# A change to a kernel

A Trainium2 kernel in raw Bass. Each change is traced through the code before it is run; then its result is given, and at the end why.

## The inputs

From the reference program:

~~~python
D_MODEL = 2048
BATCH = 1
SEQ = 512
DEPTH = 1
SGU_WIDTH = D_MODEL
SGU_GROUPS = 8
SGU_GROUP_DIM = SGU_WIDTH // SGU_GROUPS
SGU_CHUNK = 128
GLA_HEADS = 4
GLA_KEY_WIDTH = D_MODEL // 2
GLA_VALUE_WIDTH = D_MODEL
GLA_HEAD_K = GLA_KEY_WIDTH // GLA_HEADS
GLA_HEAD_V = GLA_VALUE_WIDTH // GLA_HEADS
GLA_GATE_RANK = 16
GLA_GATE_TEMP = 16.0
GLA_CHUNK = 64
PEER_HEADS = 8
PEER_N_KEYS = 128
PEER_N_EXPERTS = PEER_N_KEYS * PEER_N_KEYS
PEER_QUERY_DIM = 256
PEER_HALF = PEER_QUERY_DIM // 2
PEER_TOPK = 16
PEER_TOKEN_BLOCK = 64
EPS = 1e-6
IN_SPLIT_SIZES = (SGU_WIDTH, SGU_WIDTH,
                  GLA_KEY_WIDTH, GLA_KEY_WIDTH,
                  GLA_VALUE_WIDTH, GLA_VALUE_WIDTH,
                  GLA_GATE_RANK,
                  D_MODEL, D_MODEL)
IN_WIDTH = sum(IN_SPLIT_SIZES)
kernel_name = "hybrid_sgu_gla_peer_block"
_drawn_inputs = setup_inputs
def setup_inputs(seed: int = 0) -> dict:
    key = jax.random.key(seed)
    ks = jax.random.split(key, 20)
    f32 = jnp.float32
    L, D = DEPTH, D_MODEL
    def nrm(k, shape, scale):
        return jax.random.normal(k, shape, f32) * scale
    return {
        "x": jax.random.normal(ks[0], (BATCH, SEQ, D), f32),
        "g_mix": 1.0 + nrm(ks[1], (L, D), 0.02),
        "w_in": nrm(ks[2], (L, D, IN_WIDTH), D ** -0.5),
        "w_s": nrm(ks[3], (L, SGU_GROUPS, SGU_CHUNK, SGU_CHUNK), SGU_CHUNK ** -0.5),
        "b_s": 1.0 + nrm(ks[4], (L, SGU_GROUPS, SGU_CHUNK), 0.02),
        "ln_v_g": 1.0 + nrm(ks[5], (L, SGU_WIDTH), 0.02),
        "ln_v_b": nrm(ks[6], (L, SGU_WIDTH), 0.02),
        "w_alpha_up": nrm(ks[7], (L, GLA_GATE_RANK, GLA_KEY_WIDTH), GLA_GATE_RANK ** -0.5),
        "b_alpha": nrm(ks[8], (L, GLA_KEY_WIDTH), 0.02),
        "gla_norm_g": 1.0 + nrm(ks[9], (L, GLA_HEAD_V), 0.02),
        "w_branch_a": nrm(ks[10], (L, SGU_WIDTH, D), SGU_WIDTH ** -0.5),
        "w_branch_b": nrm(ks[11], (L, GLA_VALUE_WIDTH, D), GLA_VALUE_WIDTH ** -0.5),
        "w_out": nrm(ks[12], (L, D, D), D ** -0.5),
        "g_ffn": 1.0 + nrm(ks[13], (L, D), 0.02),
        "w_query": nrm(ks[14], (L, D, PEER_HEADS * PEER_QUERY_DIM), D ** -0.5),
        "sub_keys": nrm(ks[15], (L, PEER_HEADS, 2, PEER_N_KEYS, PEER_HALF), PEER_HALF ** -0.5),
        "expert_u": nrm(ks[16], (L, PEER_N_EXPERTS, D), D ** -0.5),
        "expert_v": nrm(ks[17], (L, PEER_N_EXPERTS, D), D ** -0.5),
        "g_final": 1.0 + nrm(ks[18], (D,), 0.02),
    }
def setup_inputs(seed=0):
    import zlib
    import numpy as np
    out = dict(_drawn_inputs(seed))
    spreads = {}
    factors = {'g_mix': 3.481,
     'b_s': 8.0,
     'ln_v_g': 8.0,
     'ln_v_b': 8.0,
     'b_alpha': 8.0,
     'gla_norm_g': 8.0,
     'g_ffn': 8.0,
     'w_query': 6.018,
     'sub_keys': 6.024,
     'expert_u': 6.629,
     'expert_v': 5.993,
     'g_final': 2.841}
    for name, (base, spread) in spreads.items():
        noise = np.random.default_rng([zlib.crc32(name.encode()), seed]).standard_normal(out[name].shape)
        drawn = base * np.exp(spread * noise) if base else spread * noise
        out[name] = __import__('jax').numpy.asarray(drawn.astype(out[name].dtype))
    for name, factor in factors.items():
        out[name] = (out[name] * factor).astype(out[name].dtype)
    return out
~~~

## The kernel

This version passes the check below. Parts that the changes do not touch are left out, as marked.

~~~python
from contextlib import ExitStack, contextmanager
import concourse.bass as bass
from concourse import mybir
F32 = mybir.dt.float32
F32R = mybir.dt.float32r
U32 = mybir.dt.uint32
BF16 = mybir.dt.bfloat16
ALU = mybir.AluOpType
ACT = mybir.ActivationFunctionType
AX_X = mybir.AxisListType.X
P = 128
T = 512
D = 2048
TT = T // P
KT = D // P
BW = 512
NB = D // BW
HEADS = 4
DK, DV = 256, 512
DT = DK // P
CHUNK = 64
NCH = T // CHUNK
GROUPS = 8
RANK = 16
# ... lines 25 to 29 left out
EPS = 1e-6
GATE_TEMP = 16.0
LOWEST = -3.4e38
WTOK = 8
STAGE_TOK = 64
# ... lines 35 to 41 stand in the diff
        self.base, self.k, self.total = start, 0, 0
    def next(self, by=1):
        self.k += by
        self.total += by
        return self.base + self.k
    def now(self, off=0):
        return self.base + (self.k + off)
def positions():
    unit, acc, evac, found = 0, 0, [1] * 4, {}
    for name, units, accs, reads in (
            ("alow", 1, 0, (1, 0, 0, 0)), ("v", KT, 3 * NB, (NB,) * 4), ("gates", 2 * KT, 0, (KT, KT, 0, 0)),
            ("spatial", KT, 0, (KT // 2, KT // 2, 0, 0)),
            ("attention", 12 * HEADS, 6 * HEADS, (3 * HEADS,) * 4),
# ... lines 55 to 59 left out
        found[name] = {"unit": unit, "acc": acc, "evac": list(evac)}
        unit, acc, evac = unit + units, acc + accs, [e + r for e, r in zip(evac, reads)]
    assert unit == N_UNITS
    return found
AT = positions()
@contextmanager
def repeat(eng, n, *counts):
    with eng.Fori(0, n) as i:
        starts = [(c.base, c.k, c.total) for c, _ in counts]
        for c, per in counts:
            c.base, c.k = i * per + (c.base + c.k), 0
        yield i
        for (c, per), (_, _, total) in zip(counts, starts):
            assert c.total - total == per, (c.total - total, per)
    for (c, per), (base, k, total) in zip(counts, starts):
        c.base, c.k, c.total = base + (k + n * per), 0, total + n * per
def program(nc, x, weights, g_mix, g_ffn, g_final, w_s_t, b_s, ln_g, ln_b, w_up, b_alpha, norm_g,
            keys_t, out):
    with ExitStack() as ctx:
        place = [nc.sbuf_base + 31 & ~31]
        def at(name, shape, dtype, offset):
            return nc.alloc_sbuf_tensor_at(name, shape, dtype, offset=offset)
        def room(kilobytes):
            start = place[0]
            place[0] += int(kilobytes * 1024)
            return start
        x_high = at("x_high", [P, KT, T], F32R, room(32))
        x_low = at("x_low", [P, KT, T], F32R, room(32))
# ... lines 88 to 115 left out
        balpha = c("balpha", [P, HEADS * DT])
# ... lines 117 to 125 left out
        head_inv = c("head_inv", [P, TT])
        var = c("var", [P, TT])
        var_root = c("var_root", [P, TT])
        var_inv = c("var_inv", [P, TT])
        bn = c("bn", [P, TT, NB, 6])
# ... lines 131 to 137 stand in the diff
        lng = c("lng", [P, D])
        lnb = c("lnb", [P, D])
        bs = c("bs", [P, GROUPS, P])
        ws = c("ws", [P, GROUPS, P])
        vstage = c("vstage", [P, TT, 2 * P])
        ws_stage = c("ws_stage", [P, P])
        sgu_act = c("sgu_act", [P, 2, T])
        sgu_sum = c("sgu_sum", [P, T])
        c = Region(kept, end)
# ... lines 147 to 157 stand in the diff
        merged = c("merged", [P, KT, T])
        gate_in = c("gate_in", [P, 2, T])
        gate_mul = c("gate_mul", [P, T])
        c = Region(region_c, end)
        skeys = c("skeys", [P, 2 * PH, KEYS])
        q_t = c("q_t", [P, 2, T])
        scores = c("scores", [P, 2, T])
# ... lines 165 to 175 left out
        act_out = at("act_out", [P, 2, T], F32, end - 4096)
# ... lines 177 to 184 left out
        idx1_t = c("idx1_t", [P, T])
        idx2_t = c("idx2_t", [P, T])
        gate_rest = c("gate_rest", [P, T])
        gate_rest2 = c("gate_rest2", [P, T])
        gate_parts = c("gate_parts", [P, 3, T], BF16)
# ... lines 190 to 194 left out
        act_in = at("act_in", [P, 2, EG, T], F32, region_b)
        gates_in = at("gates_in", [P, 2, EG, T], F32, region_b + 16 * 1024)
        a_high = at("a_high", [P, 2, EG, T], F32R, region_c)
        a_low = at("a_low", [P, 2, EG, T], F32R, region_c + 16 * 1024)
        gfin = at("gfin", [P, D], F32, region_c + 32 * 1024)
        assert region_c + 40 * 1024 <= end - 4096
        bank = [ctx.enter_context(nc.psum_tensor(f"bank{b}", [P, BW], F32)) for b in range(8)]
        gates_dram = nc.dram_tensor("gates_dram", (2 * KT, P, T), F32).ap()
        act_dram = nc.dram_tensor("act_dram", (ETILES, P, T), F32).ap()
        retrieved_dram = nc.dram_tensor("retrieved_dram", (ETILES, P, T), F32).ap()
        def sem(name):
            return ctx.enter_context(nc.semaphore(name))
# ... lines 207 to 211 left out
        evac = [sem(f"evac{b}") for b in range(4)]
# ... lines 213 to 231 left out
        sgu_done = sem("sgu_done")
        gates_out = [sem("gates_out0"), sem("gates_out1")]
        wup_staged = sem("wup_staged")
        z_done = sem("z_done")
        soft_done = sem("soft_done")
# ... lines 237 to 242 stand in the diff
        att_kept = sem("att_kept")
        state_mm = sem("state_mm")
        state_done = sem("state_done")
        o_mm = sem("o_mm")
        o_done = sem("o_done")
# ... lines 248 to 273 left out
        def _(sp):
            for t in range(TT):
                sp.dma_start(xa[:, t, :], x[t * P:(t + 1) * P, :]).then_inc(x_in[t], 16)
            unit = Count()
            for u in range(3):
                n = unit.next()
# ... lines 280 to 282 left out
            with repeat(sp, (N_UNITS - 3) // 2, (unit, 2)) as i:
                for slot in (1, 0):
                    n = unit.next()
                    sp.wait_ge(low_done, n - 2)
                    src = weights[bass.ds(i * 2 + (4 - slot), 1)].rearrange("a p n -> (a p) n")
                    sp.dma_start(raw[:, slot, :], src).then_inc(raw_in[slot], 16)
        @block.gpsimd
        def _(pool):
            step = Count()
            def then(ins):
                ins.then_inc(pool_step, 1)
                pool.wait_ge(pool_step, step.next())
            nc.gpsimd.iota(iota[:], pattern=[[1, KEYS]], base=0, channel_multiplier=0,
                           allow_small_or_imprecise_dtypes=True)
            nc.gpsimd.iota(iota16[:], pattern=[[1, TOPK]], base=0, channel_multiplier=0,
                           allow_small_or_imprecise_dtypes=True)
            then(nc.gpsimd.memset(ident[:], 0.0))
            nc.gpsimd.affine_select(out=ident[:], in_=ident[:], compare_op=ALU.not_equal, fill=1.0, base=0,
                                    pattern=[[-1, P]], channel_multiplier=1).then_inc(const_made, 1)
            then(nc.gpsimd.memset(scan_keep[:], 1.0))
            nc.gpsimd.memset(scan_keep[:].rearrange("p (n c) -> p n c", c=CHUNK)[:, :, 0:1], 0.0)
# ... lines 304 to 312 stand in the diff
                                    channel_multiplier=-1).then_inc(const_made, 1)
            unit = Count()
            def low_part(slot):
                pool.wait_ge(high_done, unit.next())
# ... lines 317 to 319 left out
            with repeat(pool, (N_UNITS - 1) // 2, (unit, 2)):
# ... lines 321 to 323 left out
        def _(act):
            step = Count()
            unit, slot = Count(), 0
            slot_in = [Count(), Count()]
            turns = Count()
            def then(ins):
                ins.then_inc(act_step, 1)
                act.wait_ge(act_step, step.next())
            def high_part(first=False):
                nonlocal slot
                n = unit.next()
                if not first:
# ... lines 336 to 339 left out
            def units(n):
                return [(unit, n), (slot_in[0], 8 * n), (slot_in[1], 8 * n)]
# ... lines 342 to 346 left out
            def square_sum(t, part, start, stop):
                nc.scalar.activation(xb[:, t, start:stop], xa[:, t, start:stop], ACT.Square,
                                     accum_out=squares[:, part, t:t + 1]).then_inc(sq_done, 1)
            for b in range(4):
# ... lines 351 to 357 stand in the diff
            for t in range(TT):
                act.wait_ge(x_in[t], 16)
                square_sum(t, 0, 0, D - BW)
                square_sum(t, 1, D - BW, D)
            act.wait_ge(ms_done, 1)
            nc.scalar.activation(norm_root[:], norm_ms[:], ACT.Sqrt).then_inc(root_done, 1)
            high_part(first=True)
            high_part(first=True)
            act.wait_ge(const_in, 16 * N_CONST)
            high_turned(lambda k: gmix[:, k:k + 1])
            act.wait_ge(unit_done, 1)
            nc.scalar.activation(alow_t[0:RANK, :], bank[0][0:RANK, :], ACT.Copy).then_inc(evac[0], 1)
            high_part()
            start = AT["v"]
            acc, done = Count(start["acc"]), Count(start["unit"])
            with repeat(act, NB, *units(4), (acc, 3), (done, 4)) as nb:
                for kg in range(4):
                    now = done.next()
                    if kg == 3:
                        for t in range(TT):
                            if t < TT - 1:
                                act.wait_ge(acc_done, acc.next())
                            else:
                                act.wait_ge(unit_done, now)
                            nc.scalar.activation(xa[:, t, bass.ds(nb * BW, BW)], bank[t][:],
# ... lines 383 to 387 left out
            done = Count(start["unit"])
            read = [Count(start["evac"][j]) for j in range(2)]
            stored = [Count(), Count()]
            def gate_unit(j, index, first):
                high_part()
                act.wait_ge(unit_done, done.next())
                if not first:
                    act.wait_ge(gates_out[j], stored[j].now())
                nc.scalar.activation(sgu_act[:, j, :], bank[j][:], ACT.Sigmoid).then_inc(evac[j], 1)
                act.wait_ge(evac[j], read[j].next())
                stored[j].next(16)
                dst = gates_dram[index] if isinstance(index, int) else gates_dram[
                    bass.ds(index, 1)].rearrange("a p n -> (a p) n")
# ... lines 401 to 403 left out
            with repeat(act, KT - 1, *units(2), (done, 2), (read[0], 1), (read[1], 1), (stored[0], 16),
# ... lines 405 to 407 left out
            for j in range(2):
                act.wait_ge(gates_out[j], stored[j].now())
            done, used = Count(AT["spatial"]["unit"]), Count()
            def u_unit(j, first):
                high_part()
                act.wait_ge(unit_done, done.next())
                if not first:
                    act.wait_ge(sgu_done, used.next())
                nc.scalar.activation(sgu_act[:, j, :], bank[j][:], ACT.Gelu).then_inc(evac[j], 1)
            for j in range(2):
                u_unit(j, True)
            with repeat(act, KT // 2 - 1, *units(2), (done, 2), (used, 2)):
                for j in range(2):
                    u_unit(j, False)
            start = AT["attention"]
            done, acc = Count(start["unit"]), Count(start["acc"])
            heads, silu_used, tiles = Count(), Count(-2), Count()
# ... lines 425 to 430 stand in the diff
                for dt in range(DT):
                    bias = balpha[:, bass.ds(h * DT + dt, 1)]
                    tmp = k_inv[:, dt, :]
                    then(nc.scalar.activation(tmp, bank[6 + dt][:], ACT.Abs, bias=bias))
                for dt in range(DT):
                    tmp = k_inv[:, dt, :]
                    ins = nc.scalar.activation(tmp, tmp, ACT.Exp, scale=-1.0)
                then(ins)
                for dt in range(DT):
                    tmp = k_inv[:, dt, :]
# ... lines 441 to 444 left out
                act.wait_ge(cum_done, head)
                nc.scalar.activation(q_dec[:], k_end[:], ACT.Exp, scale=1.0 / GATE_TEMP)
                nc.scalar.activation(k_inv[:], k_end[:], ACT.Exp,
# ... lines 448 to 450 left out
                now = done.next()
                for t in range(TT):
                    if t < TT - 1:
                        act.wait_ge(acc_done, acc.next())
                    else:
                        act.wait_ge(unit_done, now)
                    nc.scalar.activation(vals[:, t, :], bank[t][:], ACT.Copy).then_inc(evac[t], 1)
# ... lines 458 to 463 left out
                act.wait_ge(ke_turned, head)
                for dt in range(DT):
                    ins = nc.scalar.activation(
                        k_end_t[:, :, dt * P:(dt + 1) * P],
# ... lines 468 to 471 left out
                def o_tile(t):
                    o = bank[5 - t % 2]
                    act.wait_ge(o_mm, tiles.next())
                    nc.scalar.activation(silu_out[:, 0, :], o[:], ACT.Square,
                                         accum_out=head_squares[:, t:t + 1])
                    nc.scalar.activation(xb[:, t, bass.ds(h * DV, DV)], o[:], ACT.Copy).then_inc(o_done, 1)
                    act.wait_ge(o_done, tiles.now())
# ... lines 479 to 487 stand in the diff
                now = done.next()
                def silu(t):
                    if t < TT - 1:
                        act.wait_ge(acc_done, acc.next())
                    else:
                        act.wait_ge(unit_done, now)
                    if t >= 2:
                        act.wait_ge(y_done, silu_used.now(t + 1))
                    nc.scalar.activation(silu_out[:, t % 2, :], bank[t][:], ACT.Silu).then_inc(evac[t], 1)
                o_tile(3)
                act.wait_ge(head_ms_done, head)
# ... lines 499 to 503 left out
            act.wait_ge(sgu_done, KT)
# ... lines 505 to 507 left out
            def load_gate(index, slot, wait):
                if wait:
                    act.wait_ge(evac[slot], read[slot].next())
                src = gates_dram[index] if isinstance(index, int) else gates_dram[
                    bass.ds(index, 1)].rearrange("a p n -> (a p) n")
                act.dma_start(gate_in[:, slot, :], src).then_inc(gate_loaded[slot], 16)
            act.wait_ge(y_done, HEADS * TT)
# ... lines 515 to 518 left out
            read = [Count(AT["merge_spatial"]["evac"][j]) for j in range(2)]
            with repeat(act, KT // 2, *units(2), (read[0], 1), (read[1], 1)) as i:
# ... lines 521 to 524 left out
            with repeat(act, KT // 2 - 1, *units(2), (read[0], 1), (read[1], 1)) as i:
# ... lines 526 to 535 left out
            with repeat(act, 2 * (NB - 1), *units(2)):
# ... lines 537 to 549 left out
            done, scans, used = Count(AT["query"]["unit"]), Count(), Count()
            def query_head(first):
# ... lines 552 to 555 left out
                for p in range(2):
                    act.wait_ge(scored, scans.next())
                    if not first:
# ... lines 559 to 561 left out
            with repeat(act, PH - 1, *units(2), (done, 2), (scans, 2), (used, 2)):
                query_head(False)
            start = AT["experts"]
            done = Count(start["unit"])
            read = [Count(start["evac"][j]) for j in range(2)]
            stored = [Count(), Count()]
            steps = Count(1)
            def expert_unit(j, index, first=False):
                high_part()
                act.wait_ge(unit_done, done.next())
                if not first:
                    act.wait_ge(act_stored[j], stored[j].now())
                nc.scalar.activation(act_out[:, j, :], bank[j][:], ACT.Gelu).then_inc(evac[j], 1)
                act.wait_ge(evac[j], read[j].next())
                stored[j].next(16)
                dst = act_dram[index] if isinstance(index, int) else act_dram[
                    bass.ds(index, 1)].rearrange("a p n -> (a p) n")
                act.dma_start(dst, act_out[:, j, :]).then_inc(act_stored[j], 16)
            def experts(n):
                return [*units(n), (done, n), (read[0], n // 2), (read[1], n // 2), (stored[0], 8 * n),
                        (stored[1], 8 * n)]
            def gate_step(j, token):
                act.wait_ge(step_mm, steps.next())
                for half in range(2):
                    where = stage[:, :, bass.ds(token + 4 * half, 4)] if not isinstance(
                        token, int) else stage[:, :, token + 4 * half:token + 4 * half + 4]
                    ins = nc.scalar.activation(
                        where.rearrange("p i t -> p t i"),
                        bank[4 + 2 * j + half][:].rearrange("p (t i) -> p t i", i=P), ACT.Copy)
                ins.then_inc(step_out, 1)
            def pairs(n, index, then_do=None):
                with repeat(act, n, *experts(2)) as i:
# ... lines 594 to 606 left out
            def stage_units(s, first=False, last=False):
                index = s * STAGE_UNITS + LEAD
                if not first:
                    act.wait_ge(stage_out, kept_stages.now())
# ... lines 611 to 615 left out
                act.wait_ge(step_out, steps.now(1))
                index = index + STAGE_TOK // WTOK
                for n in range(STAGE_UNITS - STAGE_TOK // WTOK):
# ... lines 619 to 624 left out
                    elif last:
                        if n == PIECES:
                            act.wait_ge(stage_out, kept_stages.now())
# ... lines 628 to 631 left out
            def load_pair(group, slot):
                for dram, tile in ((act_dram, act_in), (retrieved_dram, gates_in)):
                    src = dram[group * EG:(group + 1) * EG] if isinstance(group, int) else dram[
                        bass.ds(group * EG, EG)]
# ... lines 636 to 642 left out
            n_stages = T // STAGE_TOK
            stage_units(0, first=True)
            with repeat(act, n_stages - 2, *experts(STAGE_UNITS), (steps, STAGE_TOK // WTOK),
# ... lines 646 to 660 left out
            for j in range(2):
                act.wait_ge(act_stored[j], stored[j].now())
# ... lines 663 to 666 left out
            with repeat(act, n_groups // 2 - 2, *units(8), (products, 2), (lows, 2)) as i:
# ... lines 668 to 691 left out
        def _(dve):
            step = Count()
            turns, xh = Count(), Count()
            def then(ins):
                ins.then_inc(dve_step, 1)
                dve.wait_ge(dve_step, step.next())
            def norm_rows(k):
                dve.wait_ge(sq_done, 2 * TT * (k + 1))
                then(nc.vector.tensor_tensor(squares_sum[:], squares[:, 0, :], squares[:, 1, :], ALU.add))
                nc.vector.tensor_scalar(norm_ms[:], squares_sum[:], 1.0 / D, EPS, ALU.mult,
# ... lines 702 to 704 left out
                for t in range(TT):
                    nc.vector.tensor_scalar(xb[:, t, :], xa[:, t, :], norm_inv[:, t:t + 1], None,
                                            ALU.mult).then_inc(normed, 1)
            def low_turned(gain):
                for k in range(KT):
                    dve.wait_ge(xh_done, xh.next())
                    nc.vector.scalar_tensor_tensor(
                        out=x_low[:, k, :], in0=bank[4 + k % 4][:], scalar=gain(k),
                        in1=x_high[:, k, :].bitcast(F32), op0=ALU.mult, op1=ALU.subtract).then_inc(xl_done, 1)
            norm_rows(0)
            low_turned(lambda k: gmix[:, k:k + 1])
            read = [Count(AT["v"]["evac"][t]) for t in range(TT)]
            with repeat(dve, NB, (step, 1), *[(read[t], 1) for t in range(TT)]) as nb:
                for t in range(TT):
                    dve.wait_ge(evac[t], read[t].next())
                    ins = nc.vector.bn_stats(bn[:, t, bass.ds(nb, 1), :].rearrange("p a s -> p (a s)"),
                                             xa[:, t, bass.ds(nb * BW, BW)])
# ... lines 722 to 728 left out
            for t in range(TT):
                ins = nc.vector.tensor_scalar(xa[:, t, :], xa[:, t, :], mean_var[:, t, 0:1], var_inv[:, t:t + 1],
                                              ALU.subtract, ALU.mult)
            then(ins)
            read = [Count(AT["spatial"]["evac"][j]) for j in range(2)]
            mixes, products = Count(), Count()
            dve.wait_ge(const_made, 2)
            def over_tokens(ap, n):
                return ap.unsqueeze(1).to_broadcast([P, TT, n])
            with repeat(dve, GROUPS, (mixes, 2), (products, 2), (read[0], 1), (read[1], 1), (step, 3)) as g:
                nc.vector.tensor_copy(ws_stage[:], ws[:, bass.ds(g, 1), :].rearrange("p a t -> p (a t)"))
                then(nc.vector.tensor_tensor(vstage[:], xa[:, :, bass.ds(g * (2 * P), 2 * P)],
                                             over_tokens(lng[:, bass.ds(g * (2 * P), 2 * P)], 2 * P), ALU.mult))
                nc.vector.tensor_tensor(vstage[:], vstage[:],
                                        over_tokens(lnb[:, bass.ds(g * (2 * P), 2 * P)], 2 * P),
                                        ALU.add).then_inc(vstage_done, 1)
                for j in range(2):
                    dve.wait_ge(mixed, mixes.next())
                    then(nc.vector.tensor_tensor(
                        sgu_sum[:].rearrange("p (t c) -> p t c", c=P),
                        bank[4 + j][:].rearrange("p (t c) -> p t c", c=P),
                        bs[:, bass.ds(g, 1), :].to_broadcast([P, TT, P]), ALU.add))
                    dve.wait_ge(evac[j], read[j].next())
                    nc.vector.tensor_tensor(
                        xa[:, :, bass.ds(g * (2 * P) + j * P, P)],
                        sgu_sum[:].rearrange("p (t c) -> p t c", c=P),
                        sgu_act[:, j, :].rearrange("p (t c) -> p t c", c=P), ALU.mult).then_inc(sgu_done, 1)
                    dve.wait_ge(sgu_done, products.next())
            nc.vector.memset(att_t[:], 0.0)
            start = AT["attention"]
# ... lines 759 to 769 stand in the diff
                                                  0.0, ALU.add, ALU.min)
                then(ins)
                then(nc.vector.tensor_tensor(q_dec[:], q_dec[:], k_inv[:], ALU.subtract))
                for dt in range(DT):
                    ins = nc.vector.tensor_tensor_scan(k_end[:, dt, :], scan_keep[:], q_dec[:, dt, :], 0.0,
# ... lines 775 to 781 stand in the diff
                for dt in range(DT):
                    dve.wait_ge(unit_done, done.next())
                    read[dt].next()
                    nc.vector.tensor_tensor(k_inv[:, dt, :], bank[dt][:], k_inv[:, dt, :],
                                            ALU.mult).then_inc(evac[dt], 1)
                    dve.wait_ge(evac[dt], read[dt].now())
# ... lines 788 to 794 stand in the diff
                    read[2 + dt].next()
# ... lines 796 to 813 stand in the diff
                dve.wait_ge(o_done, tiles.now(TT))
                nc.vector.tensor_scalar(head_ms[:], head_squares[:], 1.0 / DV, EPS, ALU.mult,
                                        ALU.add).then_inc(head_ms_done, 1)
                dve.wait_ge(head_rooted, head)
                then(nc.vector.reciprocal(head_inv[:], head_root[:]))
                for t in range(TT):
                    tiles.next()
                    dve.wait_ge(evac[t], read[t].next())
                    nc.vector.scalar_tensor_tensor(
                        out=xb[:, t, bass.ds(h * DV, DV)], in0=xb[:, t, bass.ds(h * DV, DV)],
                        scalar=head_inv[:, t:t + 1], in1=silu_out[:, t % 2, :], op0=ALU.mult,
                        op1=ALU.mult).then_inc(y_done, 1)
# ... lines 826 to 831 left out
            done = Count(AT["merge_spatial"]["unit"])
            loads = [Count(), Count()]
            with repeat(dve, KT // 2, (done, 2), (loads[0], 16), (loads[1], 16)) as i:
                for j in range(2):
                    dve.wait_ge(unit_done, done.next())
                    dve.wait_ge(gate_loaded[j], loads[j].next(16))
                    nc.vector.tensor_tensor(merged[:, bass.ds(i * 2 + j, 1), :].rearrange("p a t -> p (a t)"),
                                            bank[j][:], gate_in[:, j, :], ALU.mult).then_inc(evac[j], 1)
            low_turned(lambda k: normg[:, k % (DV // P):k % (DV // P) + 1])
            read = [Count(AT["merge_attention"]["evac"][j]) for j in range(2)]
            merges = Count()
            with repeat(dve, KT // 2, (merges, 2), (done, 2), (loads[0], 16), (loads[1], 16), (read[0], 1),
                        (read[1], 1)) as i:
                for j in range(2):
                    dve.wait_ge(unit_done, done.next())
                    dve.wait_ge(gate_loaded[j], loads[j].next(16))
                    nc.vector.tensor_tensor(gate_mul[:], bank[j][:], gate_in[:, j, :],
                                            ALU.mult).then_inc(evac[j], 1)
                    dve.wait_ge(evac[j], read[j].next())
                    tile = merged[:, bass.ds(i * 2 + j, 1), :].rearrange("p a t -> p (a t)")
# ... lines 852 to 858 left out
            done, acc = Count(start["unit"]), Count(start["acc"])
            dve.wait_ge(x_again, 16)
            with repeat(dve, NB, (done, 4), (acc, 3)) as nb:
                for t in range(TT):
# ... lines 863 to 866 left out
                    where = xa[:, t, bass.ds(nb * BW, BW)]
# ... lines 868 to 891 left out
            with repeat(dve, PH, (scans, 2), (step, 13)) as h:
                for p in range(2):
# ... lines 894 to 896 left out
                    nc.vector.tensor_copy(
                        all_i[:, :, p, bass.ds(h, 1), :].rearrange("p t a k -> p t (a k)"),
                        top_i[:, :, p, :]).then_inc(topped, 1)
                for t in range(TT):
                    ins = nc.vector.tensor_tensor(
                        cand[:, t, :].rearrange("p (a b) -> p a b", b=TOPK),
                        top_v[:, t, 0, :].unsqueeze(2).to_broadcast([P, TOPK, TOPK]),
                        top_v[:, t, 1, :].unsqueeze(1).to_broadcast([P, TOPK, TOPK]), ALU.add)
# ... lines 905 to 907 left out
                nc.vector.tensor_copy(all_best[:, :, bass.ds(h, 1), :].rearrange("p t a k -> p t (a k)"), best[:])
                nc.vector.tensor_copy(all_pos[:, :, bass.ds(h, 1), :].rearrange("p t a k -> p t (a k)"), pos[:])
# ... lines 910 to 913 left out
            nc.vector.tensor_tensor(best_v, best_v,
                                    peer_sum[:, 0, :].unsqueeze(2).to_broadcast([P, TT * PH, TOPK]),
# ... lines 916 to 920 left out
            for t in range(TT):
                for p in range(2):
                    then(nc.vector.tensor_tensor(onehot16[:], iota16[:].unsqueeze(1).to_broadcast([P, P, TOPK]),
                                                 pos_f[:, p, t, :].unsqueeze(2).to_broadcast([P, P, TOPK]),
                                                 ALU.is_equal))
                    then(nc.vector.tensor_tensor(
                        picked[:].rearrange("p (h k) a -> p h k a", k=TOPK),
                        onehot16[:].rearrange("p (h k) a -> p h k a", k=TOPK),
                        all_i[:, t, p, :, :].unsqueeze(2).to_broadcast([P, PH, TOPK, TOPK]), ALU.mult))
# ... lines 930 to 933 left out
            nc.vector.tensor_tensor(best_v, best_v,
                                    peer_sum[:, 1, :].unsqueeze(2).to_broadcast([P, TT * PH, TOPK]),
                                    ALU.mult).then_inc(slots_done, 1)
# ... lines 937 to 956 left out
            def product(slot):
                dve.wait_ge(pair_in[slot], pairs[slot].next(32))
                nc.vector.tensor_tensor(act_in[:, slot, :, :], act_in[:, slot, :, :], gates_in[:, slot, :, :],
                                        ALU.mult).then_inc(product_done, 1)
# ... lines 961 to 965 left out
            done, acc = Count(start["unit"]), Count(start["acc"])
# ... lines 967 to 981 left out
            with repeat(dve, ETILES // EG // 2 - 1, (done, 2 * NB), (acc, 6 * NB), (pairs[0], 32),
# ... lines 983 to 988 left out
            for t in range(TT):
# ... lines 990 to 992 left out
                nc.vector.tensor_scalar(norm_ms[:, t:t + 1], squares_sum[:, t:t + 1], 1.0 / D, EPS, ALU.mult,
# ... lines 994 to 996 left out
                nc.vector.scalar_tensor_tensor(out=xb[:, t, :], in0=xa[:, t, :], scalar=norm_inv[:, t:t + 1],
                                               in1=gfin[:], op0=ALU.mult, op1=ALU.mult).then_inc(normed, 1)
        @block.tensor
        def _(pe):
            unit, slot = Count(), 0
            free = [Count() for _ in range(4)]
            filled = Count()
            def weights_ready():
                pe.wait_ge(low_done, unit.next())
            def column(b, tile_waits=None):
                nonlocal slot
                weights_ready()
                pe.wait_ge(evac[b], free[b].next())
                for k in range(KT):
                    if tile_waits is not None:
                        pe.wait_ge(xl_done, tile_waits * KT + k + 1)
                    w = slice(k * P, (k + 1) * P)
# ... lines 1014 to 1019 left out
            def block_unit(kg, refill=None, pause=lambda n: None):
# ... lines 1021 to 1023 left out
                for t in range(TT):
                    if kg == 0:
                        pe.wait_ge(evac[t], free[t].next())
                    for kk in range(4):
# ... lines 1028 to 1030 left out
                        x_t, w = slice(t * P, (t + 1) * P), slice(kk * BW, (kk + 1) * BW)
                        for left, right, first, last in ((x_high, high, k == 0, False), (x_high, low, False, False),
                                                         (x_low, high, False, k == KT - 1)):
                            ins = nc.tensor.matmul(bank[t][:], left[:, k, x_t], right[:, slot, w], start=first,
# ... lines 1035 to 1043 left out
            def banks(n):
                return [(free[b], n) for b in range(4)]
            refills = Count()
            def turn(src):
                base = refills.now()
                for k in range(KT):
                    if k >= 4:
                        pe.wait_ge(xl_done, base + k - 3)
# ... lines 1052 to 1060 left out
            with repeat(pe, NB, (unit, 4), *banks(1)):
                for kg in range(4):
                    block_unit(kg)
            with repeat(pe, KT, (unit, 2), (free[0], 1), (free[1], 1)):
# ... lines 1065 to 1067 left out
            def u_group(first):
                group = groups.next()
                for j in range(2):
# ... lines 1071 to 1073 left out
                    if not first:
                        pe.wait_ge(sgu_done, mixes.next())
                    for t in range(TT):
                        ins = nc.tensor.matmul(bank[4 + j][:, t * P:(t + 1) * P], vstage[:, t, j * P:(j + 1) * P],
                                               ws_stage[:], start=True, stop=True)
                    ins.then_inc(mixed, 1)
# ... lines 1080 to 1090 stand in the diff
                ins.then_inc(z_done, 1)
                for kg in range(1, 4):
                    block_unit(kg)
                column(0)
                column(1)
                column(2)
                pe.wait_ge(k_done, head)
                for dt in range(DT):
                    for t in range(TT):
                        ins = nc.tensor.transpose(bank[4 + dt][:, t * P:(t + 1) * P],
# ... lines 1101 to 1153 stand in the diff
            column(0, tile_waits=1)
            column(1)
            with repeat(pe, KT // 2 - 1, *column_pair):
                column(0)
                column(1)
            refills = Count(2 * KT)
            pe.wait_ge(y_done, HEADS * TT)
# ... lines 1161 to 1163 left out
            with repeat(pe, KT // 2 - 1, *column_pair):
# ... lines 1165 to 1168 left out
            with repeat(pe, NB - 1, (unit, 4), *banks(1)):
# ... lines 1170 to 1176 left out
            def query_head(h, first):
                column(0, tile_waits=4 if first else None)
                column(1)
                for p in range(2):
                    pe.wait_ge(evac[p], free[p].now(1))
                    if not first:
                        pe.wait_ge(scores_done, scans.next())
                    for t in range(TT):
                        k = skeys[:, p, :] if first else skeys[:, bass.ds(h * 2 + p, 1), :].rearrange(
# ... lines 1186 to 1190 left out
            with repeat(pe, PH - 1, *column_pair, (scans, 2)) as h:
                query_head(h + 1, False)
            with repeat(pe, LEAD // 2, *column_pair):
# ... lines 1194 to 1213 left out
            with repeat(pe, T // STAGE_TOK, (unit, STAGE_UNITS), (free[0], STAGE_UNITS // 2),
                        (free[1], STAGE_UNITS // 2), (made, spt), (outs, spt)):
                with repeat(pe, spt // 2, *column_pair, (made, 2), (outs, 2)):
# ... lines 1217 to 1219 left out
                with repeat(pe, (STAGE_UNITS - spt) // 2, *column_pair):
# ... lines 1221 to 1223 left out
            with repeat(pe, ETILES // EG // 2, (unit, 2 * NB), *banks(2 * NB), (lows, 2)):
                for g in range(2):
                    pe.wait_ge(al_done, lows.next())
                    for db in range(NB):
                        weights_ready()
                        for t in range(TT):
                            pe.wait_ge(evac[t], free[t].next())
                            for e in range(EG):
                                a_t, w = slice(t * P, (t + 1) * P), slice(e * BW, (e + 1) * BW)
# ... lines 1233 to 1240 left out
_CONSTS = ("g_mix", "g_ffn", "g_final", "w_s_t", "b_s", "ln_g", "ln_b", "w_up", "b_alpha", "norm_g", "keys_t")
def kernel(**inputs):
# ... lines 1243 to 1253 left out
    for name, n in (("u", D), ("v", D), ("q", HEADS * DK), ("k", HEADS * DK), ("vals", HEADS * DV),
                    ("r", HEADS * DV), ("alow", RANK), ("gate_a", D), ("gate_b", D)):
# ... lines 1256 to 1261 left out
    for h in range(HEADS):
        stream += [blocks(part("vals", h * DV, DV)), columns(part("k", h * DK, DK)),
                   columns(part("q", h * DK, DK)), blocks(part("r", h * DV, DV))]
# ... lines 1265 to 1269 left out
    arrays = {
        "x": a["x"][0],
        "weights": np.concatenate(stream),
        "g_mix": a["g_mix"][0].reshape(KT, P).T,
        "g_ffn": a["g_ffn"][0].reshape(KT, P).T,
        "g_final": a["g_final"],
        "w_s_t": a["w_s"][0].transpose(2, 0, 1),
# ... lines 1277 to 1286 left out
    ins = {name: nc.dram_tensor(name, value.shape, mybir.dt.from_np(value.dtype), kind="ExternalInput").ap()
           for name, value in arrays.items()}
# ... lines 1289 to 1292 left out
~~~

## The check

Each version is built for the chip and then run in the instruction-level simulator with its race detector on. The run must end, and the outputs must be finite and agree with the reference within bounds. A version can fail by a data race, a semaphore race, a deadlock, NaN or inf, wrong values, a read of memory that it has not written, or a refusal by the build. The simulator fills memory that was never written with NaN and refuses most reads of bytes that still belong to an earlier tile. The race detector takes semaphore waits and drains, with what follows from them, as order. Queue order serves between TensorE's matmuls and transposes, except in the row-tile case below; on another engine it does not order a compute instruction's write after an earlier compute instruction's read, whatever the distance. It also counts as data races, when nothing orders them, two engines on one PSUM bank and 32-partition quadrant, reads included; two matmuls from different row tiles of one tiling mode into one bank and quadrant; and two Pool instructions in which different Q7 cores both read or both write the same 16 partitions, the cores being counted from each operand's start partition. A wait on an engine's compute instruction covers its earlier compute instructions. Most reads of SBUF or PSUM bytes last written under another tensor's name are refused, padding included.

## Change 1, to the kernel above

~~~diff
--- before.py
+++ after.py
@@ -35,7 +35,7 @@
 LEAD = 16
 STAGE_UNITS = (ETILES - LEAD) // (T // STAGE_TOK)
 PIECES = 4
-N_CONST = 9
+N_CONST = 8
 N_UNITS = 1 + KT + 2 * KT + KT + HEADS * (2 * 2 + 4 + 4) + 4 * KT + ETILES + ETILES
 class Count:
     def __init__(self, start=0):
@@ -131,7 +131,6 @@
         mean_var = c("mean_var", [P, TT, 2])
         c = Region(region_c, end)
         alow_t = c("alow_t", [P, T])
-        wup = c("wup", [P, HEADS * DK])
         scan_keep = c("scan_keep", [P, T])
         att_keep = c("att_keep", [P, P])
         kept = c.at
@@ -147,11 +146,14 @@
         k_inv = c("k_inv", [P, DT, T])
         k_end = c("k_end", [P, DT, T])
         q_dec = c("q_dec", [P, DT, T])
+        q_in = c("q_in", [P, DT, T])
         vals = c("vals", [P, TT, DV])
         k_end_t = c("k_end_t", [P, TT, DK])
         att_t = c("att_t", [P, TT, P])
         state = c("state", [P, DT, DV])
         decay = c("decay", [P, DT, NCH])
+        k_decay = c("k_decay", [P, DT, NCH])
+        q_decay = c("q_decay", [P, DT, NCH])
         wup_stage = c("wup_stage", [P, DK])
         silu_out = c("silu_out", [P, 2, DV])
         c = Region(region_c, end)
@@ -237,6 +239,7 @@
         cum_done = sem("cum_done")
         exps_done = sem("exps_done")
         k_done = sem("k_done")
+        q_done = sem("q_done")
         ke_turned = sem("ke_turned")
         ke_done = sem("ke_done")
         att_done = sem("att_done")
@@ -304,9 +307,6 @@
             then(nc.gpsimd.memset(att_keep[:], 1.0))
             then(nc.gpsimd.affine_select(out=att_keep[:], in_=att_keep[:], compare_op=ALU.is_ge, fill=0.0,
                                          base=0, pattern=[[1, P]], channel_multiplier=-1))
-            second = att_keep[:, CHUNK:P]
-            then(nc.gpsimd.affine_select(out=second, in_=second, compare_op=ALU.is_ge, fill=0.0, base=-CHUNK,
-                                         pattern=[[0, CHUNK]], channel_multiplier=1))
             pool.wait_ge(const_in, 16 * N_CONST)
             nc.gpsimd.affine_select(out=ws[:], in_=ws[:], compare_op=ALU.is_ge, fill=0.0, base=0,
                                     pattern=[[0, GROUPS], [1, P]],
@@ -351,7 +351,7 @@
                 act.sem_inc(evac[b], 1)
             act.sem_inc(step_out, 2)
             for dst, src in ((gmix[:], g_mix), (gffn[:], g_ffn), (normg[:], norm_g), (balpha[:], b_alpha),
-                             (wup[0:RANK, :], w_up), (ws[:], w_s_t),
+                             (ws[:], w_s_t),
                              (lng[:], ln_g.partition_broadcast(P)), (lnb[:], ln_b.partition_broadcast(P)),
                              (bs[:].rearrange("p g t -> p (g t)"), b_s.partition_broadcast(P))):
                 act.dma_start(dst, src).then_inc(const_in, 16)
@@ -425,6 +425,7 @@
             with repeat(act, HEADS, *units(12), (done, 12), (acc, 6), (heads, 1), (silu_used, TT),
                         (tiles, TT), (step, 3)) as h:
                 head = heads.next()
+                act.dma_start(wup_stage[0:RANK, :], w_up[:, bass.ds(h * DK, DK)]).then_inc(wup_staged, 16)
                 high_part()
                 done.next()
                 act.wait_ge(z_done, head)
@@ -479,9 +480,9 @@
                 done.next()
                 high_part()
                 o_tile(0)
+                o_tile(1)
                 done.next()
                 high_part()
-                o_tile(1)
                 o_tile(2)
                 done.next()
                 high_part()
@@ -759,11 +760,9 @@
             done, heads, states = Count(start["unit"]), Count(), Count()
             read = [Count(start["evac"][t]) for t in range(TT)]
             tiles = Count()
-            with repeat(dve, HEADS, (done, 12), (heads, 1), (states, NCH - 1), (tiles, TT),
-                        *[(read[t], 3) for t in range(TT)], (step, 3)) as h:
+            with repeat(dve, HEADS, (done, 12), (heads, 1), (states, TT - 1), (tiles, TT),
+                        *[(read[t], 3) for t in range(TT)], (step, 6)) as h:
                 head = heads.next()
-                nc.vector.tensor_copy(wup_stage[0:RANK, :],
-                                      wup[0:RANK, bass.ds(h * DK, DK)]).then_inc(wup_staged, 1)
                 dve.wait_ge(soft_done, head)
                 for dt in range(DT):
                     ins = nc.vector.tensor_scalar(q_dec[:, dt, :], bank[6 + dt][:], balpha[:, bass.ds(h * DT + dt, 1)],
@@ -775,7 +774,13 @@
                                                        ALU.mult, ALU.add)
                 ins.then_inc(cum_done, 1)
                 dve.wait_ge(exps_done, head)
-                nc.vector.tensor_copy(decay[:], q_dec[:].rearrange("p d (n c) -> p d n c", c=CHUNK)[:, :, :, CHUNK - 1])
+                then(nc.vector.tensor_copy(decay[:], q_dec[:].rearrange(
+                    "p d (n c) -> p d n c", c=CHUNK)[:, :, :, CHUNK - 1]))
+                in_pairs = [tile[:].rearrange("p d (t b) -> p (d t) b", b=2) for tile in (decay, k_decay, q_decay)]
+                nc.vector.memset(q_decay[:], 1.0)
+                then(nc.vector.tensor_copy(k_decay[:], decay[:]))
+                nc.vector.tensor_tensor(in_pairs[1][:, :, 0], in_pairs[0][:, :, 0], in_pairs[0][:, :, 1], ALU.mult)
+                then(nc.vector.tensor_copy(in_pairs[2][:, :, 1], in_pairs[0][:, :, 0]))
                 done.next(4)
                 for t in range(TT):
                     read[t].next()
@@ -788,7 +793,7 @@
                     ins = nc.vector.tensor_tensor(
                         k_end[:, dt, :].rearrange("p (n c) -> p n c", c=CHUNK),
                         k_inv[:, dt, :].rearrange("p (n c) -> p n c", c=CHUNK),
-                        decay[:, dt, :].unsqueeze(2).to_broadcast([P, NCH, CHUNK]), ALU.mult)
+                        k_decay[:, dt, :].unsqueeze(2).to_broadcast([P, NCH, CHUNK]), ALU.mult)
                 ins.then_inc(k_done, 1)
                 for dt in range(DT):
                     dve.wait_ge(unit_done, done.next())
@@ -796,18 +801,24 @@
                     nc.vector.scalar_tensor_tensor(out=q_dec[:, dt, :], in0=bank[2 + dt][:], scalar=float(DK) ** -0.5,
                                                    in1=q_dec[:, dt, :], op0=ALU.mult,
                                                    op1=ALU.mult).then_inc(evac[2 + dt], 1)
+                    dve.wait_ge(evac[2 + dt], read[2 + dt].now())
+                    ins = nc.vector.tensor_tensor(
+                        q_in[:, dt, :].rearrange("p (n c) -> p n c", c=CHUNK),
+                        q_dec[:, dt, :].rearrange("p (n c) -> p n c", c=CHUNK),
+                        q_decay[:, dt, :].unsqueeze(2).to_broadcast([P, NCH, CHUNK]), ALU.mult)
+                ins.then_inc(q_done, 1)
                 dve.wait_ge(att_done, head)
                 nc.vector.memset(wait_at[:], 0.0)
                 nc.vector.copy_predicated(att_t[:], att_keep[:].bitcast(U32).unsqueeze(1).to_broadcast([P, TT, P]),
                                           bank[4][:].rearrange("p (t c) -> p t c", c=P)).then_inc(att_kept, 1)
-                for n in range(NCH - 1):
+                for n in range(TT - 1):
                     dve.wait_ge(state_mm, states.next())
                     for dt in range(DT):
                         if n == 0:
                             ins = nc.vector.tensor_copy(state[:, dt, :], bank[6 + dt][:])
                         else:
                             ins = nc.vector.scalar_tensor_tensor(
-                                out=state[:, dt, :], in0=state[:, dt, :], scalar=decay[:, dt, n:n + 1],
+                                out=state[:, dt, :], in0=state[:, dt, :], scalar=k_decay[:, dt, 2 * n:2 * n + 1],
                                 in1=bank[6 + dt][:], op0=ALU.mult, op1=ALU.add)
                     ins.then_inc(state_done, 1)
                 done.next(4)
@@ -1080,11 +1091,12 @@
             u_group(True)
             with repeat(pe, GROUPS - 1, (unit, 2), (free[0], 1), (free[1], 1), (groups, 1), (mixes, 2)):
                 u_group(False)
-            heads, states, o_tiles = Count(), Count(), Count()
-            with repeat(pe, HEADS, (unit, 12), *banks(3), (heads, 1), (states, NCH - 1), (o_tiles, TT)):
+            heads, states, o_tiles, stages = Count(), Count(), Count(), Count()
+            with repeat(pe, HEADS, (unit, 12), *banks(3), (heads, 1), (states, TT - 1), (o_tiles, TT),
+                        (stages, 16)):
                 head = heads.next()
                 block_unit(0)
-                pe.wait_ge(wup_staged, head)
+                pe.wait_ge(wup_staged, stages.next(16))
                 for dt in range(DT):
                     ins = nc.tensor.matmul(bank[6 + dt][:], wup_stage[0:RANK, dt * P:(dt + 1) * P],
                                            alow_t[0:RANK, :], start=True, stop=True)
@@ -1101,53 +1113,47 @@
                                                   k_end[:, dt, t * P:(t + 1) * P], ident[:])
                 ins.then_inc(ke_turned, 1)
                 column(3)
-                def scores_of_pairs():
+                def pair_scores():
                     pe.wait_ge(ke_done, head)
-                    for dt in range(DT):
-                        pe.wait_ge(evac[2 + dt], free[2 + dt].now(dt_after[dt]))
+                    pe.wait_ge(q_done, head)
                     for t in range(TT):
+                        first = slice(t * P, t * P + CHUNK)
+                        second = slice(t * P + CHUNK, (t + 1) * P)
                         for dt in range(DT):
-                            ins = nc.tensor.matmul(bank[4][:, t * P:(t + 1) * P], k_inv[:, dt, t * P:(t + 1) * P],
-                                                   q_dec[:, dt, t * P:(t + 1) * P], start=(dt == 0),
-                                                   stop=(dt == DT - 1))
+                            nc.tensor.matmul(bank[4][0:CHUNK, t * P:(t + 1) * P], k_inv[:, dt, first],
+                                             q_in[:, dt, t * P:(t + 1) * P], start=(dt == 0), stop=(dt == DT - 1))
+                        for dt in range(DT):
+                            ins = nc.tensor.matmul(bank[4][CHUNK:P, t * P + CHUNK:(t + 1) * P], k_inv[:, dt, second],
+                                                   q_dec[:, dt, second], start=(dt == 0), stop=(dt == DT - 1))
                     ins.then_inc(att_done, 1)
-                def chunk(n):
-                    t, half = n // 2, n % 2
-                    half_rows = slice(half * CHUNK, (half + 1) * CHUNK)
+                def pair_output(t):
                     o = bank[5 - t % 2]
-                    if n == 0:
+                    if t == 0:
                         pe.wait_ge(att_kept, head)
-                    if half == 0:
-                        if t >= 2:
-                            pe.wait_ge(o_done, o_tiles.now(-1))
-                        o_tiles.next()
-                        if n == 0:
-                            for c in range(2):
-                                nc.tensor.matmul(o[c * CHUNK:(c + 1) * CHUNK, :],
-                                                 att_t[:, 0, c * CHUNK:(c + 1) * CHUNK], vals[:, 0, :],
-                                                 start=True, stop=(c == 0))
-                        else:
-                            nc.tensor.matmul(o[:], att_t[:, t, :], vals[:, t, :], start=True, stop=False)
-                    if n > 0:
+                    if t >= 2:
+                        pe.wait_ge(o_done, o_tiles.now(-1))
+                    o_tiles.next()
+                    ins = nc.tensor.matmul(o[:], att_t[:, t, :], vals[:, t, :], start=True, stop=(t == 0))
+                    if t > 0:
                         pe.wait_ge(state_done, states.now())
                         for dt in range(DT):
-                            ins = nc.tensor.matmul(o[half_rows, :], q_dec[:, dt, n * CHUNK:(n + 1) * CHUNK],
-                                                   state[:, dt, :], start=False,
-                                                   stop=(dt == DT - 1))
-                    if half == 1:
-                        ins.then_inc(o_mm, 1)
-                    if n < NCH - 1:
-                        states.next()
-                        for dt in range(DT):
-                            ins = nc.tensor.matmul(bank[6 + dt][:], k_end_t[half_rows, t, dt * P:(dt + 1) * P],
-                                                   vals[half_rows, t, :], start=True, stop=True)
-                        ins.then_inc(state_mm, 1)
-                dt_after = [1, 1]
+                            ins = nc.tensor.matmul(o[:], q_in[:, dt, t * P:(t + 1) * P], state[:, dt, :],
+                                                   start=False, stop=(dt == DT - 1))
+                    ins.then_inc(o_mm, 1)
+                def pair_state(t):
+                    states.next()
+                    for dt in range(DT):
+                        ins = nc.tensor.matmul(bank[6 + dt][:], k_end_t[:, t, dt * P:(dt + 1) * P], vals[:, t, :],
+                                               start=True, stop=True)
+                    ins.then_inc(state_mm, 1)
                 def pause(place):
                     if place == 0:
-                        scores_of_pairs()
-                    elif 2 <= place < 2 + NCH:
-                        chunk(place - 2)
+                        pair_scores()
+                    elif place in (2, 4, 6, 8):
+                        t = place // 2 - 1
+                        pair_output(t)
+                        if t < TT - 1:
+                            pair_state(t)
                 for kg in range(4):
                     block_unit(kg, pause=lambda n: pause(3 * kg + n))
             column_pair = [(unit, 2), (free[0], 1), (free[1], 1)]
~~~

### Trace

**Step 1. The hunks in order.**
- `N_CONST` goes from 9 to 8.
- `wup` is dropped (4096 bytes per partition), so `kept` moves down.
- `q_in` [P,2,512], `k_decay` and `q_decay` [P,2,8] join the attention layout, before `wup_stage`.
- The semaphore `q_done` is new.
- `att_keep` loses its second `affine_select`, so its upper right block is kept.
- The `w_up` constant load is gone.
- ACT now issues a DMA of one head of `w_up` into `wup_stage`, adding 16 to `wup_staged`, as the first thing of each head.
- `o_tile(1)` moves before the next `high_part`.
- DVE loses its copy into `wup_stage`. Its `step` goes to 6 and its `states` to TT - 1.
- DVE builds `k_decay` and `q_decay`, `k_end` uses `k_decay`, and `q_in` is made. State updates go by pairs.
- PE waits `stages.next(16)`. Scores, outputs and states go by pairs in banks 4 to 7.

**Step 2. Constants.** The DMA tuple list now holds gmix, gffn, normg, balpha, ws, lng, lnb and bs, which is 8. `16 * N_CONST` = 128 is exactly what arrives. The removed Pool `then` call used `pool_step` with its own count, so `const_made` still gets its increments.

**Step 3. The mask.** `att_keep` keeps column c ≥ row p over 128 by 128. The block with rows 64..127 and columns 0..63 is masked, and PE no longer writes it in bank 4. `copy_predicated` leaves `att_t` at its memset zeros there. Rows 0..63 with columns 64..127 are written by the first matmul of each t, so no unwritten value is taken.

**Step 4. Arithmetic.** For a pair (d0, d1), `k_decay` = (d0·d1, d1) and `q_decay` = (1, d0).
- For a query in the second chunk and a key in the first, q_dec·d0·k_inv is the right factor.
- Second with second uses `q_dec` alone, which is also right.
- `k_end` carries both chunks to the pair's end, and the state for n = 1, 2 is scaled by `k_decay[2n]`, the whole pair's decay.

The product into `in_pairs[1]` comes after a `then` that covers the `k_decay` copy and the `q_decay` memset. DVE `then` calls rise by decay, k_decay and q_decay: 3 + 3 = 6.

**Step 5. PE score groups.** The outputs are `bank[4][0:CHUNK]` and `bank[4][CHUNK:P]`, both with 128 contraction rows. Are these different row tiles? No: they differ by column tile and quadrant. Each dt pair is closed before the next start flag in those quadrants, and the Trainium skill's PSUM page confines that flag's clearing to the written quadrants of the bank. `ke_done` and `q_done` order the inputs.

**Step 6. Outputs and states.** `pair_output` at t = 0 has one matmul, start and stop. At t = 1, 2, 3 it waits `state_done` 1, 2, 3, then adds two more. `pair_state` runs for t = 0, 1, 2, giving `state_mm` 1, 2, 3 against DVE's three waits. At t = 2 and 3 `o_done` must reach 1 and 2 before banks 5 and 4 are reused. Counts agree.

**Step 7. `o_tile(1)` earlier.** It needs the `o_mm` at place 4, which belongs to `block_unit(1)`. The weights for that unit precede the `high_part` printed before `o_tile(0)`, or are that one. Lines 472 to 478 hold the rest of that order only in part. The printed calls show no cycle.

**Step 8. The new writer of `wup_stage`, later heads.** Could head 2's DMA overwrite what head 1's z matmul reads? ACT has waited `z_done` 1, and `ins.then_inc(z_done, 1)` follows both z matmuls. Closed. PE waits 16, 32, 48, 64, one DMA in flight at a time.

**Step 9. The same DMA, first head.** Which bytes lie under `wup_stage`? Both layouts start at `kept`.

SGU layout:
- lng 0..8192, lnb ..16384, bs ..20480, ws ..24576.
- vstage ..28672, ws_stage ..29184, sgu_act ..33280.
- `sgu_sum` 33280..35328.

Attention layout:
- k_inv ..4096, k_end ..8192, q_dec ..12288, q_in ..16384.
- vals ..24576, k_end_t ..28672, att_t ..30720, state ..34816.
- decay ..34880, k_decay ..34944, q_decay ..35008.
- `wup_stage` 35008..36032.

Bytes 35008..35328 of partitions 0..15 belong to both `sgu_sum` and `wup_stage`. `Region`'s rounding is in left-out lines, but every size is a multiple of 64, so a usual 32-byte or 64-byte rounding changes nothing, and 128 would still leave an overlap.

**Step 10. Does a wait order them?** The old copy ran on DVE after DVE's `dve.wait_ge(sgu_done, products.next())` reached 16. The new DMA is on ACT.
- ACT's last SGU waits are `act.wait_ge(sgu_done, used.next())`. The first two units have none, and 7 trips of 2 take `used` to 14.
- After the Gelu of unit 16, ACT goes straight through Count assignments to the `repeat` and the `act.dma_start` on `wup_stage`. Those lines are all printed.
- `act.wait_ge(sgu_done, KT)` stands only after attention.

Products 15 and 16 both write `sgu_sum` with `tensor_tensor` from `bank[4 + j]` and read it again. Product 16 needs `evac[1]` from that last Gelu, so its read of `sgu_sum` comes after ACT has reached the DMA.

**Step 11. Could ACT know through another engine?** Its last `unit_done` wait covers PE's second column unit of the group. DVE's product 16 itself depends on the following Gelu, so no earlier wait can imply it. The DMA's write and DVE's read of `sgu_sum` are unordered on every schedule. A DVE write landing after the DMA would also spoil head 0's gate weights, but that read by PE comes later than the collision.

**Step 12. Weighing.** The mask, decay factors, counts and PSUM groups hold up. The fault is the first-head `wup_stage` load, moved from DVE's order to ACT, over bytes that DVE still uses as `sgu_sum`. A stale-owner read at PE's z matmul is possible, but is met after the conflicting accesses. The expectation is a data race report in SBUF.

Verdict before the run: it fails with a data race (chance of passing: 5 in 100).

### Result

The version read memory that it had not written, or went out of bounds.

~~~text
RuntimeError: Attempt to read data for sbuf tensor sgu_sum_88 (id: 45) accessed memory that's potentially conflicting with
  - wup_stage_100 (line 81, 
~~~

## Trying a fix

Steps 9 to 11 found it: a DVE read of `sgu_sum_88` (id 45) meets `wup_stage_100`, whose owner line 81 is the allocation, on bytes 35008..35328. ACT must see all KT products (`sgu_done` 16) before head 0's DMA; one wait before the loop suffices.

~~~diff
--- before.py
+++ after.py
@@ -423,4 +423,5 @@
             done, acc = Count(start["unit"]), Count(start["acc"])
             heads, silu_used, tiles = Count(), Count(-2), Count()
+            act.wait_ge(sgu_done, KT)
             with repeat(act, HEADS, *units(12), (done, 12), (acc, 6), (heads, 1), (silu_used, TT),
                         (tiles, TT), (step, 3)) as h:
~~~

Product 16 now finishes before the DMA, and ACT's later writes over `lng`, `bs` and `ws` regain the order that DVE's copy used to give. The last Gelu and its weights precede the wait, so PE and DVE can reach 16 without ACT. Head reuse of `wup_stage` stays behind `z_done`. What remains is a hidden fault in the pair arithmetic or in the earlier `o_tile(1)`, whose surrounding lines are partly left out. Chance of passing: 88 in 100.

The patched version passed the check.

The run confirms that one wait before the head loop closes the reported read; the patched version was not run on a chip. It cures the fault and keeps the pair form whole. The try claims too much where it says that ACT's later writes over `lng`, `bs` and ws regain an order. ACT writes `vals`, which lies over `bs` and `ws`, only after `act.wait_ge(cum_done, head)`, and DVE reaches `cum_done` after all its products. It writes `k_inv`, over `lng`, only after `z_done`, which PE reaches after the last mix; that mix needs `vstage`, made after the last read of `lng`. Those orders were never lost, and the DMA was the exposed write. The cost is that ACT's first load and first `high_part` of attention can no longer overlap products 15 and 16. The same wait directly before `act.dma_start(wup_stage[0:RANK, :]` would also serve; the later `act.wait_ge(sgu_done, KT)` is now redundant.

## Why change 1 failed

The deciding rule is the check's: most reads of SBUF or PSUM bytes last written under another tensor's name are refused. Before the change DVE itself wrote the stage, after its wait for all KT products, so its last read of `sgu_sum` was already over.

A chip would be exposed too: the Trainium skill's overview calls unsynchronised access to the same memory a real hazard.

The trace in hindsight. The cause was found in steps 9 to 11, but step 12 chose the wrong class: "The expectation is a data race report in SBUF." It weighed the ownership refusal only at "PE's z matmul" and placed it after the conflicting accesses. Step 10 already held the nearer read, the `tensor_tensor` that takes `sgu_sum[:]` into `xa`. Which check speaks first depends on DMA timing and is not settled by the code alone.

Step 11's "on every schedule" holds for the missing order, not for the order in which the accesses land. Step 10's "comes after ACT has reached the DMA" claims too much in the same way: the Gelu's increment of `evac[1]` leaves nothing to hold ACT back from the DMA, but does not show that ACT has issued it. Step 9's byte ranges and step 8's claim for later heads hold. The spoiled gate weights in step 11 come from the same missing wait, which the patched version adds.

To carry over. When a load moves to another engine and its buffer overlays an earlier phase's buffer, add up both layouts and check that the new load is ordered, by a wait of its own issuer or through another engine's, after the last read and the last write of the old buffer. If the two names differ, weigh an ownership refusal at that reader as well as a race.
